# A change to a kernel

A Trainium2 kernel in raw Bass. Each change is traced through the code before it is run; then its result is given, and at the end why.

## The inputs

From the reference program:

~~~python
D_MODEL = 1024
BATCH = 1
SEQ = 1024
DEPTH = 1
BRANCH_WIDTH = D_MODEL // 2
N_BRANCH = 3
HG_HEADS = 4
HG_HEAD_DIM = BRANCH_WIDTH // HG_HEADS
HG_CHUNK = 16
S5_GROUP_CH = 16
S5_GROUPS = BRANCH_WIDTH // S5_GROUP_CH
S5_STATE = 64
RG_BLOCKS = 4
RG_BLOCK_W = BRANCH_WIDTH // RG_BLOCKS
RG_CONV = 4
RG_C = 8.0
IN_COLS = 4 * BRANCH_WIDTH + BRANCH_WIDTH + 2 * BRANCH_WIDTH + N_BRANCH * D_MODEL
N_EXPERTS = 64
N_EXPERT_GROUPS = 8
TOPK_GROUPS = 4
TOP_K = 8
EXPERT_HIDDEN = D_MODEL // 4
ROUTED_SCALE = 2.5
MOE_BLOCK = 128
DN_ALPHA = (2 * DEPTH) ** 0.25
DN_BETA = (8 * DEPTH) ** -0.25
LN_EPS = 1e-5
RMS_EPS = 1e-6
kernel_name = 'hybrid_hgrn2_s5_rglru_moe_deepnorm'
~~~

The reference program's inputs, by name, type and shape:

~~~text
x: float32 [1, 1024, 1024]
w_in: float32 [1, 1024, 6656]
b_gate: float32 [1, 3072]
hgrn_lb_logits: float32 [1, 512]
hgrn_norm_w: float32 [1, 512]
s5_a_re: float32 [1, 32, 64]
s5_a_im: float32 [1, 32, 64]
s5_b_re: float32 [1, 32, 64, 16]
s5_b_im: float32 [1, 32, 64, 16]
s5_c_re: float32 [1, 32, 16, 64]
s5_c_im: float32 [1, 32, 16, 64]
s5_d: float32 [1, 512]
s5_log_dt: float32 [1, 32]
s5_glu_w: float32 [1, 512, 512]
s5_glu_b: float32 [1, 512]
rg_conv_w: float32 [1, 4, 512]
rg_conv_b: float32 [1, 512]
rg_wa: float32 [1, 4, 128, 128]
rg_ba: float32 [1, 512]
rg_wx: float32 [1, 4, 128, 128]
rg_bx: float32 [1, 512]
rg_lambda: float32 [1, 512]
w_branch: float32 [1, 3, 512, 1024]
w_out: float32 [1, 1024, 1024]
ln1_g: float32 [1, 1024]
ln1_b: float32 [1, 1024]
router_w: float32 [1, 1024, 64]
router_bias: float32 [1, 64]
exp_w1: float32 [1, 64, 1024, 256]
exp_w3: float32 [1, 64, 1024, 256]
exp_w2: float32 [1, 64, 256, 1024]
sh_w1: float32 [1, 1024, 256]
sh_w3: float32 [1, 1024, 256]
sh_w2: float32 [1, 256, 1024]
ln2_g: float32 [1, 1024]
ln2_b: float32 [1, 1024]
~~~

## The kernel

This version passes the check below. Parts that the changes do not touch are left out, as marked.

~~~python
from contextlib import ExitStack
import numpy as np
import concourse.bass as bass
from concourse import mybir
F32 = mybir.dt.float32
BF16 = mybir.dt.bfloat16
I32 = mybir.dt.int32
F32R = mybir.dt.float32r
ALU = mybir.AluOpType
ACT = mybir.ActivationFunctionType
AX = mybir.AxisListType.X
P = 128
D = 1024
T = 1024
KD = D // P
W = 512
WT = W // P
HALF = 512
# ... lines 19 to 24 stand in the diff
SC = 8
NM = T // SC
E, TOPK, NG = 64, 8, 8
EH = 256
NH = KD * 2 * EH
# ... lines 30 to 54 left out
CV = {}
_o = 0
for _n, _k in (("lb", 4), ("nw", 4), ("glub", 4), ("convw", 16), ("convb", 4), ("ba", 4), ("bx", 4), ("lam", 4), ("bgate", 24)):
# ... lines 58 to 77 left out
def weight_source(n):
    if n < W_LAST:
        i, r = divmod(n, HEADW)
# ... lines 81 to 84 left out
def weight_used(n):
    if n < W_LAST:
        i, r = divmod(n, HEADW)
# ... lines 88 to 93 left out
def branch_used(m):
    if m < B_GB:
        i, r = divmod(m, 2)
# ... lines 97 to 99 left out
class Chain:
    def __init__(self, eng, sem):
        self.eng, self.sem, self.base, self.n = eng, sem, 0, 0
    def add(self, ins):
        self.n += 1
        ins.then_inc(self.sem, 1)
    def wait(self):
        self.eng.wait_ge(self.sem, self.base + self.n)
    def link(self, ins):
        self.add(ins)
        self.wait()
# ... lines 111 to 116 left out
def build(nc, a, out, dbg=None):
    ctx = ExitStack()
    with ctx:
        def sem(name):
            return ctx.enter_context(nc.semaphore(name))
        def sbx(stack, name, shape, dt=F32):
            return stack.enter_context(nc.sbuf_tensor(name, shape, dt))
        def sb(name, shape, dt=F32):
            return sbx(ctx, name, shape, dt)
        ps = [ctx.enter_context(nc.psum_tensor(f"ps{i}", [P, HALF], F32)) for i in range(8)]
        PB4 = ps[4:8]
        x1d = nc.dram_tensor("x1_rows", [NROW, D], F32, kind="Internal").ap()
        both = nc.dram_tensor("ffn_rows", [2 * NROW, D], F32, kind="Internal").ap()
        accd = both.rearrange("(r a) d -> a r d", a=2)
        tabd = nc.dram_tensor("places_table", [E * EROW + P, 2], F32, kind="Internal").ap()
        yBd = nc.dram_tensor("yB_kept", [P, WT, T], F32, kind="Internal").ap()
        mixd = nc.dram_tensor("mix_kept", [P, KD, T], F32, kind="Internal").ap()
# ... lines 134 to 141 stand in the diff
        sp4 = sb("sp4", [P, WT, 8])
        lb1 = sb("lb1", [P, 2, WT])
        eps = sb("eps", [P, 2])
        lay_a = ExitStack()
        ring = sbx(lay_a, "ring", [P, 6, KD, P])
# ... lines 147 to 195 left out
        qs = sbx(lay_3, "qs", [P, T])
        kk = sbx(lay_3, "kk", [P, T])
        Gd = sbx(lay_3, "Gd", [P, T])
        qF = sbx(lay_3, "qF", [P, T])
        kG = sbx(lay_3, "kG", [P, T])
        vtok = sbx(lay_3, "vtok", [P, NCH, P])
# ... lines 202 to 207 stand in the diff
        mixT = sbx(lay_4, "mixT", [P, KD, T])
        xrt = sbx(lay_4, "xrt", [P, D])
        xr = xrt[:, :]
        lay_4.close()
        lay_2.close()
# ... lines 213 to 288 left out
        at = sbx(lay_m, "at", [P, STEPS], BF16)
# ... lines 290 to 336 left out
        s_const = sem("constants_built")
        s_pool = sem("pool_chain")
# ... lines 339 to 378 left out
        h_q = sem("head_q_ready")
        h_k = sem("head_k_F_ready")
        h_F = sem("head_F_level")
        h_G = sem("head_G_level")
        h_qF = sem("head_qF_ready")
# ... lines 384 to 389 stand in the diff
        h_o = sem("head_output_done")
        g_mix = sem("gate_mixed")
        s_wo = sem("w_out_loaded")
        s_ln1 = sem("ln1_router_bias_ln2_loaded")
        s_xr = sem("x_rows_loaded")
# ... lines 395 to 475 left out
        H13 = (slice(0, NH // 2), slice(NH // 2, NH))
        W2 = slice(NH, NW)
# ... lines 478 to 483 left out
        def tail_sp(sp):
# ... lines 485 to 489 left out
            def weights(o, slot, part):
                src = a["experts"][o] if isinstance(o, int) else a["experts"][bass.ds(o, 1)].rearrange("o p n -> (o p) n")
                for cols in ((W2,) if part else H13):
                    sp.dma_start(wraw[slot][:, cols], src[:, cols]).then_inc((w_h, w_o)[part][slot], 16)
# ... lines 494 to 502 left out
            for t in range(KD):
# ... lines 504 to 508 left out
                if t == 0:
# ... lines 510 to 512 left out
                    for part in range(2):
                        weights(0, 0, part)
# ... lines 515 to 585 left out
        def tail_pool(pool, ch):
# ... lines 587 to 591 left out
            for k in range(2):
                for q in range(4):
                    r = slice(q * TRASH // 4, (q + 1) * TRASH // 4)
# ... lines 595 to 632 left out
            def named_gather(c):
# ... lines 634 to 636 left out
                ch.link(g.tensor_copy(ix[:, c % 2:c % 2 + 1], slt[:, c, 0:1]))
# ... lines 638 to 685 left out
            for c in range(SHB, SHB + 4):
                named_gather(c)
                if c == SHB + 1:
                    ch.link(g.tensor_copy(ixo[:], slt[:, OVC, 0:1]))
# ... lines 690 to 698 left out
        def tail_pe(pe):
            mm, tr = nc.tensor.matmul, nc.tensor.transpose
            def project_out(t, h):
# ... lines 702 to 706 left out
                cols = slice(h * HALF, (h + 1) * HALF)
                for k in range(KD):
                    if t == 0 and h == 0:
                        pe.wait_ge(s_wol, k + 1)
                    for n, (p, q) in enumerate(((1, 1), (1, 0), (0, 1))):
                        ins = mm(ps[b][:], m[p][:, k], (woutr, woh)[q][:, k, cols], start=k == 0 and n == 0, stop=k == KD - 1 and n == 2)
                ins.then_inc(k_full[b], 1)
            def turn_x1(t):
                pe.wait_ge(s_x1, t + 1)
                pe.wait_ge(s_x1T, t)
                for k in range(KD):
                    ins = tr(ps[4 + k // 4][:, (k % 4) * P:(k % 4 + 1) * P], x1[:, t % 2, k * P:(k + 1) * P], ident[:])
                ins.then_inc(s_xtr, 1)
            def logits(t):
# ... lines 721 to 724 left out
                for k in range(KD):
                    ins = mm(o, x1T[:, k, :], rwt[:, k, :], start=k == 0, stop=k == KD - 1)
                ins.then_inc(s_lg, 1)
            def places(k):
                pe.wait_ge(s_sel, 2 * k + 1)
                for t in (2 * k, 2 * k + 1):
                    o = ps[7][:, t * E:(t + 1) * E] if k < 3 else ps[5][:, PLC + (t - 6) * E:PLC + (t - 5) * E]
                    ins = mm(o, before[:], selb[:, t], start=True, stop=t == 0)
                    for t2 in range(t):
                        ins = mm(o, ones_b[:], selb[:, t2], start=False, stop=t2 == t - 1)
                if k == 3:
                    for t in range(KD):
                        mm(ps[5][:, E:2 * E], ones_b[:], selb[:, t], start=t == 0, stop=t == KD - 1)
                    for t in range(KD):
                        ins = mm(ps[5][:, 2 * E:2 * E + 1], selb[:, t:t + 2].rearrange("p t e -> p (t e)"), ones_b[:, 0:1],
# ... lines 740 to 752 left out
            def turn(k, gathered, c16, c):
# ... lines 754 to 758 left out
                for q in range(KD):
                    ins = tr(ps[q // 4][:, (q % 4) * P:(q % 4 + 1) * P], rows[:, k, q * P:(q + 1) * P], ident[:])
                ins.then_inc(e_T, 1)
            def product(o, left, slot, c0, first, last):
                for n, (x, w) in enumerate(((1, whi), (1, wlo), (0, whi))):
                    ins = mm(o, left(x), w[slot][:, c0:c0 + HALF], start=first and n == 0, stop=last and n == 2)
# ... lines 765 to 777 left out
            def turn_hidden(c, u):
# ... lines 779 to 781 left out
                for q in range(2):
                    ins = tr(ps[4][:, q * P:(q + 1) * P], hm[:, u, q * P:(q + 1) * P], ident[:])
# ... lines 784 to 794 left out
            def turn_overflow(n, turned):
# ... lines 796 to 798 left out
                for q in range(KD):
                    ins = tr(ps[q // 4][:, (q % 4) * P:(q % 4 + 1) * P], xgo[:, q * P:(q + 1) * P], ident[:])
                ins.then_inc(e_oT, 1)
            def tiles():
                return [(t, slice(t * OVR, (t + 1) * OVR)) for t in range(4)]
            def overflow_hidden(i, j):
# ... lines 805 to 809 left out
                for q in range(0, KD, 2):
                    for t, rows in tiles():
                        k, c0 = q + t % 2, t // 2 * EH
                        ins = mm(ps[5][rows, 0:EH], xoT[:, k, (j - 2) * OVR:(j - 1) * OVR],
                                 wraw[slot][:, k * 2 * EH + c0:k * 2 * EH + c0 + EH], start=q == 0, stop=q == KD - 2)
                ins.then_inc(e_oH, 1)
            def overflow_sums(i, j):
                pe.wait_ge(e_oP, i * 4 + (j - 1 + ONE))
                for q in range(2):
                    ins = mm(ps[5][:, EH + q * 2 * OVR:EH + (q + 1) * 2 * OVR], hpart[:, q * P:(q + 1) * P],
                             fold[:, :, :].rearrange("p n r -> p (n r)"), start=True, stop=True)
                ins.then_inc(e_oS, 1)
            def overflow_output(i, j):
# ... lines 823 to 828 left out
                for q in range(2):
                    for t, rows in tiles():
                        c0 = NH + q * D + t * (D // 4)
                        ins = mm(ps[4][rows, EH:2 * EH], hto[:, q], wraw[slot][:, c0:c0 + D // 4], start=q == 0, stop=q == 1)
                ins.then_inc(e_oY, 1)
            def count_ranks():
                pe.wait_ge(s_marks, 1)
                mm(ps[5][:, RNK:RNK + E], ones_b[0:E], above[0:E], start=True, stop=True).then_inc(s_sums, 1)
            def order_steps():
                pe.wait_ge(s_marks, 2)
                mm(ps[5][:, ORD:ORD + E], own_b[0:E], at[0:E, 0:E], start=True, stop=True)
                mm(ps[5][:, ORD + E:ORD + STEPS], ones_b[0:E], at[0:E, E:STEPS], start=True, stop=True)
                mm(ps[5][:, ROW:ROW + 2], at[0:E, 0:P], rows_b[0:E], start=True, stop=True)
                mm(ps[5][0:E, ROW + 2:ROW + 3], ao[0:E], rows_b[0:E, 0:1], start=True, stop=True).then_inc(s_sums, 1)
# ... lines 843 to 953 left out
        def tail_act(act, ch):
# ... lines 955 to 980 left out
            def deviation(t):
                act.wait_ge(s_var, t + 1)
                A(mv[:, 2:3], mv[:, 1:2], ACT.Sqrt, bias=eps[:, 0:1]).then_inc(s_std, 1)
# ... lines 984 to 1140 left out
            def moments(t):
# ... lines 1142 to 1145 left out
                ch.wait()
# ... lines 1147 to 1150 left out
                ch.wait()
                ch.link(A(p[:, 4:5], p[:, 2:3], ACT.Identity, bias=p[:, 3:4]))
                A(m[:, 2:3], p[:, 4:5], ACT.Sqrt, bias=eps[:, 0:1], scale=1.0 / D).then_inc(s_std, 1)
            for t in range(KD):
# ... lines 1155 to 1157 left out
                else:
                    act.wait_ge(s_var, KD + t + 1 - len([n for n in ACT_MOMENTS if n < t]))
                    A(m[:, 2:3], m[:, 1:2], ACT.Sqrt, bias=eps[:, 0:1]).then_inc(s_std, 1)
# ... lines 1161 to 1164 left out
        def tail_dve(dve, ch):
            V = nc.vector
            tt, ts, stt = V.tensor_tensor, V.tensor_scalar, V.scalar_tensor_tensor
            L, N = ch.link, ch.add
            bc = lambda x, shape: x.broadcast_to(shape)
            def layernorm(x, st, m, gb, var, std, done, t):
                for h in range(2):
                    N(V.bn_stats(st[:, h, :], x[:, h * HALF:(h + 1) * HALF]))
                ch.wait()
# ... lines 1174 to 1179 left out
            def normalised(t, between):
# ... lines 1181 to 1186 left out
                for h in range(2):
# ... lines 1188 to 1190 left out
                    stt(x[:, cols], xr[:, cols], ALPHA, ps[b][:], ALU.mult, ALU.add).then_inc(k_free[b], 1)
# ... lines 1192 to 1195 left out
                ch.wait()
# ... lines 1197 to 1203 left out
            def select(k):
# ... lines 1205 to 1212 left out
                ch.wait()
# ... lines 1214 to 1217 left out
                L(tt(g2[:], g2[:], bc(tri[:].unsqueeze(1), [P, 2, NG, NG]), ALU.mult))
# ... lines 1219 to 1221 left out
                N(tt(v4(ma), v4(bi), bc(gc[:, 1].unsqueeze(3), [P, 2, NG, 8]), ALU.mult))
                L(ts(gc[:, 2], gc[:, 1], BIG, -BIG, ALU.mult, ALU.add))
                L(tt(v4(ma), v4(ma), bc(gc[:, 2].unsqueeze(3), [P, 2, NG, 8]), ALU.add))
                for t in range(2):
                    N(V.max(m8[:, t, :], ma[:, t, :]))
                ch.wait()
                for t in range(2):
                    N(V.match_replace(out=mr[:, t, :], in_to_replace=m8[:, t, :], in_values=ma[:, t, :], imm_value=-3 * BIG))
                ch.wait()
                ts(selb[:, 2 * k:2 * k + 2], mr[:], -2 * BIG, None, ALU.is_lt).then_inc(s_sel, 1)
                for t in range(2):
                    N(stt(wt[:, t], mr[:, t], -2 * BIG, sc[:, t0 + t], ALU.is_lt, ALU.mult, accum_out=den[:, t:t + 1]))
                ch.wait()
                L(V.reciprocal(den[:], den[:]))
                for t in range(2):
                    N(ts(wt[:, t], wt[:, t], den[:, t:t + 1], 2.5, ALU.mult, ALU.mult))
                ch.wait()
            def weigh(t):
                spent = [x.rearrange("p t a b -> p (t a b)") for x in (g1[:], g2[:], top2[:])] + [ma[:].rearrange("p t e -> p (t e)")]
                for j in range(TOPK):
                    N(stt(spent[j // 2][:, j % 2 * E:(j % 2 + 1) * E], key[:, t % 2], k8[:, t % 2, j:j + 1], wt[:, t % 2],
                          ALU.is_equal, ALU.mult, accum_out=tokw[:, t, j, 1:2]))
                ch.wait()
            def name_places(k):
                dve.wait_ge(s_pos, k + 1)
                pos = (ps[7][:, 2 * k * E:(2 * k + 2) * E] if k < 3 else ps[5][:, PLC:PLC + 2 * E]).rearrange("p (t e) -> p t e", t=2)
                tt(key[:], pos, bc(row0[:].unsqueeze(1), [P, 2, E]), ALU.add).then_inc(s_sel, 1)
# ... lines 1249 to 1252 left out
                ch.wait()
# ... lines 1254 to 1262 left out
            def mark():
                dve.wait_ge(s_tw, 10)
                L(V.tensor_copy(N_, ps[5][:, E:2 * E + 1]))
                L(stt(K_, N_, float(E), tie[:], ALU.mult, ALU.add))
# ... lines 1267 to 1273 left out
                N(V.tensor_reduce(pick[:], ident[:, 0:4 * (BIGB + 1)].rearrange("p (c q) -> p c q", q=4), AX, ALU.add))
                L(V.tensor_reduce(part4[:], ident[:, :].rearrange("p (c q) -> p q c", q=4), AX, ALU.add))
            def rank():
# ... lines 1277 to 1286 left out
                N(tt(D0[:, 0:E - 1], M_[:, 1:E], ident[:, 0:E - 1], ALU.mult))
# ... lines 1288 to 1297 left out
                N(stt(last(D0), ident[:, E - 1:E], 2.0 * E * 16, last(D0), ALU.mult, ALU.add))
# ... lines 1299 to 1301 left out
                N(V.tensor_tensor_scan(row(END), ones[:, 0:E], row(LB), 0.0, ALU.mult, ALU.add))
                N(ts(at[:, 0:E], cnt[:, 0:E], last(S_), None, ALU.is_equal))
                L(stt(last(D0), last(LB), -4.0, last(D0), ALU.mult, ALU.add))
                N(ts(rows_b[:, 1:2], last(D0), float(RS), None, ALU.add))
                N(V.tensor_copy(rows_b[:, 0:1], own[:, 0:1]))
                L(tt(row(X_), row(END), ident[:, 0:E], ALU.mult))
# ... lines 1308 to 1314 left out
            def order():
# ... lines 1316 to 1321 left out
                L(stt(name[:, 5:6], ps[5][:, ROW:ROW + 1], name[:, 2:3], name[:, 4:5], ALU.mult, ALU.add))
                L(ts(idx4[:], cnt[:, 0:4], name[:, 5:6], None, ALU.add))
                dve.sem_inc(s_ord, 1)
            def place_overflow():
                dve.wait_ge(s_scat, 16 * (KD * TOPK + 5))
                L(tt(tabX[0:E], bc(tabO.unsqueeze(2), [E, 2, 4, OVR]), bc(part4[0:E].unsqueeze(1).unsqueeze(3), [E, 2, 4, OVR]), ALU.mult))
# ... lines 1328 to 1347 left out
            def rowsT_low(k, t):
                dve.wait_ge(e_Te, t)
                for b in range(2):
                    r = slice(4 * b, 4 * b + 4)
# ... lines 1352 to 1366 left out
            def last_rows(i):
                dve.sem_inc(go, 1)
                for k, j in enumerate(PLACED):
# ... lines 1370 to 1372 left out
            def last_places(i, k):
                dve.wait_ge(e_H, i * BODY + (LASTB + SHB - 1))
                tt(where[:, k], bc(cnt[:, 0:P].unsqueeze(1), [P, KD, P]), bc(dest[:, k, 0:KD].unsqueeze(2), [P, KD, P]),
# ... lines 1376 to 1381 left out
            def rows_low(i, j):
                for h in range(2):
                    cols = slice(h * HALF, (h + 1) * HALF)
                    dve.wait_ge(s_mh, KD + h + 1)
                    tt(yl[:, 0, cols], yo[:, j % 2, cols], rows_high(0)[:, cols].bitcast(F32), ALU.subtract).then_inc(s_ml, 1)
            def scaled_low(j):
                k = len(PLACED) - 1
                for h in range(2):
                    cols = slice(h * HALF, (h + 1) * HALF)
                    dve.wait_ge(s_mh, KD + 2 * k + h + 1)
                    stt(yl[:, k, cols], ps[6 + h][:], wx[:, j % 2:j % 2 + 1], rows_high(k)[:, cols].bitcast(F32), ALU.mult, ALU.subtract).then_inc(s_ml, 1)
# ... lines 1393 to 1441 left out
            blocks = ident[:, :].rearrange("p (j r) -> p j r", j=4)
            for c in range(2, SHB - 2):
# ... lines 1444 to 1451 left out
                else:
# ... lines 1453 to 1455 left out
                    L(V.tensor_copy(spread, bc(blocks.unsqueeze(2), [P, 4, 4, OVR])))
# ... lines 1457 to 1523 left out
            for t in range(KD + 1):
                if t < KD and t not in ACT_MOMENTS:
# ... lines 1526 to 1528 left out
                    ch.wait()
                    V.bn_aggr(fmv[:, t, 0:2], fst[:, t % 2].rearrange("p a b -> p (a b)")).then_inc(s_var, 1)
                if t >= 1:
                    m, x = fmv[:, t - 1], fr[:, t - 1, 0]
                    dve.wait_ge(s_std, KD + t)
                    L(V.reciprocal(m[:, 3:4], m[:, 2:3]))
                    for h in range(2):
                        cols = slice(h * HALF, (h + 1) * HALF)
                        ins = stt(x[:, cols], ps[2 * ((t - 1) % 4) + h][:], m[:, 0:1], ln2[:, 0, cols], ALU.subtract, ALU.mult)
# ... lines 1538 to 1540 left out
                    ch.wait()
                    dve.wait_ge(f_free, t)
                    stt(x, x, m[:, 3:4], ln2[:, 1], ALU.mult, ALU.add).then_inc(f_y, 1)
# ... lines 1544 to 1561 left out
        def _(sp):
# ... lines 1563 to 1597 left out
            for half in range(2):
# ... lines 1599 to 1601 left out
                if half == 0:
# ... lines 1603 to 1605 left out
                    for s, t in enumerate((T_F, T_Q, T_G, T_V)):
# ... lines 1607 to 1655 left out
        def _(pool):
# ... lines 1657 to 1659 left out
            ch.add(g.memset(ident[:], 0.0))
            ch.add(g.memset(before[:], 1.0))
            ch.add(g.memset(ones[:], 1.0))
            ch.add(g.memset(avg[:], 1.0 / P))
            ch.add(g.memset(mask[:], 1.0))
            ch.add(g.memset(eps[:, 0:1], LN_EPS))
            ch.add(g.memset(eps[:, 1:2], RMS_EPS))
            ch.link(g.memset(Tg, 0.0))
            ch.add(g.affine_select(out=ident[:], in_=ident[:], compare_op=ALU.not_equal, fill=1.0, base=0,
# ... lines 1669 to 1675 stand in the diff
                ch.link(g.affine_select(out=m, in_=m, compare_op=ALU.is_ge, fill=0.0, base=0,
                                        pattern=[[-2 * h, nb], [0, h]], channel_multiplier=1))
# ... lines 1678 to 1685 stand in the diff
                for n, h in enumerate(LEVELS):
                    Gv, Fv = (x[:, :].rearrange("p (b j) -> p b j", j=2 * h) for x in (Gd, Fd))
                    nb = T // (2 * h)
                    pool.wait_ge(h_F, i * 7 + (n + 1))
                    g.tensor_tensor(Gv[:, :, 0:h], Gv[:, :, 0:h], Fv[:, :, 2 * h - 1:2 * h].broadcast_to([P, nb, h]),
                                    ALU.mult).then_inc(h_G, 1)
                    pool.wait_ge(h_G, i * 7 + (n + 1))
                    pool.wait_ge(h_lvl, i * 8 + (n + 2))
                    if 0 < n < len(LEVELS) - 1:
                        kv, Gw, Kw = (x[:, :].rearrange("p (b j) -> p b j", j=4 * h)[:, :, 0:2 * h] for x in (kk, Gd, kG))
                        g.tensor_tensor(Kw, kv, Gw, ALU.mult).then_inc(h_kG, 1)
                    else:
# ... lines 1698 to 1703 stand in the diff
        @block.tensor
        def _(pe):
            mm, tr = nc.tensor.matmul, nc.tensor.transpose
            for one in (h_pe, e_hT, e_Y, e_oS, e_oY):
                pe.sem_inc(one, ONE)
            def claim(b, n):
                pe.wait_ge(k_free[b], n)
            def chunks(slot, nw, h, b, n):
                if h == 0:
                    pe.wait_ge(w_full[slot], nw)
                claim(b, n)
                for k in range(KD):
                    ins = mm(ps[b][:], ring[:, slot, k, :], xT[:, k, h * HALF:(h + 1) * HALF], start=k == 0, stop=k == KD - 1)
# ... lines 1717 to 1719 left out
            def project(slot, nw, h, b, n):
                for _ in chunks(slot, nw, h, b, n):
                    pass
            for q in range(4):
                pe.wait_ge(s_x[q], 16)
                for k in (2 * q, 2 * q + 1):
                    for t in range(2):
                        if k == 0:
                            pe.wait_ge(w_full[t], 16)
                        for h in range(2):
                            ins = mm(ps[2 * t + h][:], ring[:, t, k, :], xT[:, k, h * HALF:(h + 1) * HALF], start=k == 0, stop=k == KD - 1)
# ... lines 1731 to 1735 left out
            pe.wait_ge(s_const, 1)
            rgw = ring[:, 4].rearrange("p (a j) c -> p a j c", a=2)
            def rg_gates(j):
# ... lines 1739 to 1743 left out
                for m in range(2):
                    for h in range(2):
                        ins = mm(ps[4 + 2 * m + h][:], rgw[:, m, j, :], xcs[j][:, h * HALF:(h + 1) * HALF], start=True, stop=True)
# ... lines 1747 to 1749 left out
            for j in range(WT):
                rg_gates(j)
                for s in (2 * j, 2 * j + 1):
                    claim(s % 4, U_SU + s // 4)
                    for k in range(KD):
                        ins = mm(ps[s % 4][:], xT[:, k, s::SC], ring[:, 0:4, k, :], start=k == 0, stop=k == KD - 1)
# ... lines 1756 to 1758 left out
            def s5_half(half):
# ... lines 1760 to 1766 left out
                for q in range(2 * HP):
                    ins = tr(PB4[q // 4][:, (q % 4) * P:(q % 4 + 1) * P], u_tok[:, lo + q].rearrange("p s c -> p (s c)"), ident[:])
# ... lines 1769 to 1772 left out
                for part, src in ((0, InR), (1, InI)):
                    for q in range(HP):
                        ins = tr(PB4[2 * part + q // 4][:, (q % 4) * P:(q % 4 + 1) * P], src[:, q].rearrange("p s c -> p (s c)"), ident[:])
# ... lines 1776 to 1779 left out
                for q in range(2 * HP):
                    r = slice(NS * (q % 2), NS * (q % 2) + NS)
                    o = by_rows(q)[0:CH]
                    mm(o, Bb[r, 0, HP * half + q // 2, :], OutR[r, q // 2, 0:SC, :], start=True, stop=False)
                    ins = mm(o, Bb[r, 1, HP * half + q // 2, :], OutI[r, q // 2, 0:SC, :], start=False, stop=True)
# ... lines 1785 to 1787 left out
                for part in range(2):
                    for q in range(2 * HP):
                        o = PB4[2 * part + q // 8][NS * (q % 2):NS * (q % 2) + NS, (q // 2 % 4) * P:(q // 2 % 4 + 1) * P]
                        ins = mm(o, InT[:, part, q // 2, NS * (q % 2):NS * (q % 2) + NS], uT[:, q, :], start=True, stop=True)
# ... lines 1792 to 1795 left out
                for q in range(2 * HP):
                    r = slice(NS * (q % 2), NS * (q % 2) + NS)
                    o = by_rows(q)
                    mm(o, uT[:, q, :], Tg[:, q, :], start=True, stop=False)
                    mm(o, Hs[r, 0, q // 2, :], OutR[r, q // 2, 1:SC + 1, :], start=False, stop=False)
                    ins = mm(o, Hs[r, 1, q // 2, :], OutI[r, q // 2, 1:SC + 1, :], start=False, stop=True)
# ... lines 1802 to 1811 left out
            for half in range(2):
                for n, step in enumerate(s5_half(half)):
                    for _ in range(PB_CHUNKS[half][n]):
                        next(products)
            def turn_y(cj):
# ... lines 1817 to 1821 left out
                for s in range(SC):
                    ins = tr(PB4[2 * (cj % 2) + s // 4][:, (s % 4) * P:(s % 4 + 1) * P], ytok[:, s, cj * P:(cj + 1) * P], ident[:])
# ... lines 1824 to 1837 left out
            for e in range(WT):
                if e >= 2:
                    pe.wait_ge(s_glua, e - 1)
                for h in range(2):
                    for k in range(WT):
                        ins = mm(PB4[2 * (e % 2) + h][:], glu[:, k, e * P:(e + 1) * P], yT[:, k, h * HALF:(h + 1) * HALF],
                                 start=k == 0, stop=k == WT - 1)
                ins.then_inc(s_pe5, 1)
            def three(o, w, x, first, last):
                for n, (p, q) in enumerate(((1, 1), (1, 0), (0, 1))):
                    ins = mm(o, w[p], x[q], start=first and n == 0, stop=last and n == 2)
                return ins
            def x_product(w, h, b, n):
# ... lines 1851 to 1853 left out
                cols = slice(h * HALF, (h + 1) * HALF)
# ... lines 1855 to 1857 left out
            def branch(m, h, y, n):
# ... lines 1859 to 1861 left out
                cols = slice(h * HALF, (h + 1) * HALF)
# ... lines 1863 to 1866 left out
            def head(i, sched, last):
                for step in sched:
                    if step[0] in "wbyPR":
                        continue
                    if step == "V":
                        pe.wait_ge(k_free[3], i * 4 + (U_HL - 2))
                        pe.wait_ge(h_ev, i * 4 + ONE)
                        for n in range(NCH):
                            ins = tr(ps[4 + n // 4][:, (n % 4) * P:(n % 4 + 1) * P], vN[:, n * P:(n + 1) * P], ident[:])
                        ins.then_inc(h_pe, 1)
                    elif step[0] == "L":
                        l = int(step[1])
                        if l == 0:
# ... lines 1880 to 1888 stand in the diff
                            if l > 1:
# ... lines 1890 to 1898 stand in the diff
                        pe.wait_ge(h_kG, i * 7 + 7 + ONE)
                        for n in range(NCH):
                            ins = tr(ps[4 + n // 4][:, (n % 4) * P:(n % 4 + 1) * P], kG[:, n * P:(n + 1) * P], ident[:])
                        ins.then_inc(h_pe, 1)
                    elif step == "KV":
                        pe.wait_ge(h_ev, i * 4 + 2 + ONE)
                        for n in range(NCH - 1):
                            ins = mm(ps[4 + n // 4][:, (n % 4) * P:(n % 4 + 1) * P], kGt[:, n, :], vtok[:, n, :], start=True, stop=True)
                        ins.then_inc(h_pe, 1)
                    elif step == "O":
# ... lines 1909 to 1911 left out
                        for n in range(NCH):
                            o = ps[6 + n // 4][:, (n % 4) * P:(n % 4 + 1) * P]
                            ins = mm(o, vtok[:, n, :], St[:, n * P:(n + 1) * P], start=True, stop=n == 0)
                            if n:
                                ins = mm(o, Sall[:, n, :], qF[:, n * P:(n + 1) * P], start=False, stop=True)
# ... lines 1917 to 1922 left out
                    elif step == "M":
                        pe.wait_ge(h_ev, i * 4 + 3 + ONE)
                        for h in range(2):
                            ins = mm(ps[4 + h][:], avg[:], tmp[:, h * HALF:(h + 1) * HALF], start=True, stop=True)
# ... lines 1927 to 1943 left out
            for m, (y, w0, b0, u) in enumerate((((yU, yV), W_GB, B_GB, U_GB), ((yAl, yU), W_GA, B_GA, U_GA))):
# ... lines 1945 to 1953 left out
        def _(act):
# ... lines 1955 to 1976 left out
            def rg_gates(j):
# ... lines 1978 to 1981 left out
                for h in range(2):
                    ins = A(r[:, h * HALF:(h + 1) * HALF], PB4[h][:], ACT.Sigmoid, bias=chan[:, CV["ba"] + j:CV["ba"] + j + 1])
                ins.then_inc(s_rgact, 1)
                for h in range(2):
                    ins = A(i[:, h * HALF:(h + 1) * HALF], PB4[2 + h][:], ACT.Sigmoid, bias=chan[:, CV["bx"] + j:CV["bx"] + j + 1])
# ... lines 1987 to 1990 left out
                A(q, r, ACT.Sqrt).then_inc(s_rgsq, 1)
# ... lines 1992 to 2033 left out
            for half in range(2):
                for n, step in enumerate(s5_half(half)):
# ... lines 2036 to 2072 left out
            def gate(h, n, j, before, branch):
                act.wait_ge(g_mix, before * 2 + ONE)
                act.wait_ge(s_mixs, 16 * 2 * min(before, KD))
                evac(sig[:, h, :], h, n, ACT.Sigmoid, bias=chan[:, CV["bgate"] + KD * branch + j:CV["bgate"] + KD * branch + j + 1])
            def silus(i):
# ... lines 2078 to 2081 left out
                A(qs[:], qN, ACT.Silu).then_inc(h_q, 1)
# ... lines 2083 to 2085 left out
            def head(i, sched, last):
                for step in sched:
# ... lines 2088 to 2094 left out
                    elif step == "KT":
                        act.wait_ge(h_pe, i * 5 + 2 + ONE)
                        act.wait_ge(h_qF, i * 8 + 8 + ONE)
                        for b in range(2):
                            ins = A(tmp[:, b * HALF:(b + 1) * HALF], ps[4 + b][:], ACT.Copy)
                        ins.then_inc(h_ev, 1)
                    elif step == "O":
                        act.wait_ge(h_pe, i * 5 + 4 + ONE)
                        for b in range(2):
                            ins = A(tmp[:, b * HALF:(b + 1) * HALF], ps[6 + b][:], ACT.Square)
                        ins.then_inc(h_ev, 1)
# ... lines 2106 to 2112 stand in the diff
                        head_evac("fqgv".index(step[0]), int(step[1]), b, i * 4 + (U_HL + k), i)
                    elif step[0] == "G":
                        b, k = use(step, last)
                        t = i * 2 + int(step[1])
                        gate(int(step[2]), i * 4 + (U_HL + k), t, t, 2)
# ... lines 2118 to 2132 left out
            for e in range(WT):
# ... lines 2134 to 2140 left out
                for h in range(2):
                    ins = A(glut[:, e, h * HALF:(h + 1) * HALF], PB4[2 * (e % 2) + h][:], ACT.Sigmoid,
                            bias=chan[:, CV["glub"] + e:CV["glub"] + e + 1])
# ... lines 2144 to 2147 left out
            for m, (br, w0, b0, u) in enumerate(((1, W_GB, B_GB, U_GB), (0, W_GA, B_GA, U_GA))):
# ... lines 2149 to 2162 left out
        def _(dve):
            V = nc.vector
            tt, ts, stt = V.tensor_tensor, V.tensor_scalar, V.scalar_tensor_tensor
# ... lines 2166 to 2168 left out
            L = ch.link
# ... lines 2170 to 2178 left out
            L(V.reciprocal(w2, w))
# ... lines 2180 to 2186 left out
            L(stt(acc, acc, 2.0, sp4[:, :, 7], ALU.mult, ALU.add))
# ... lines 2188 to 2201 left out
            L(stt(p(TH), p(T0), -TP1, p(TH), ALU.mult, ALU.add))
            L(stt(p(TH), p(T0), -TP2, p(TH), ALU.mult, ALU.add))
            L(stt(p(TH), p(T0), -TP3, p(TH), ALU.mult, ALU.add))
# ... lines 2205 to 2214 left out
            def bc(x, shape):
                return x.broadcast_to(shape)
# ... lines 2217 to 2224 left out
            def pwr(dst, src, n, by):
                b3 = [P, n, GP]
                fr, fi = (bc(pt[:, x + by:x + by + 1, :], b3) for x in (UR, UI))
# ... lines 2228 to 2241 left out
            N(V.reciprocal(p(DEN), p(DEN)))
# ... lines 2243 to 2251 left out
            qr, qi = (bc(p(x).unsqueeze(2), sh) for x in (QR, QI))
# ... lines 2253 to 2255 left out
            def tables_out(half):
                gs = slice(HP * half, HP * half + HP)
                sh = [P, HP, 9, CH]
                pr, pi = (bc(view(x, 9, gs).unsqueeze(3), sh) for x in (PR, PIM))
                cr, ci = (bc(s5w[:, x, gs].unsqueeze(2), sh) for x in (2, 3))
                t = scr[:, 0:HP * 9 * CH].rearrange("p (g j c) -> p g j c", g=HP, j=9)
                for g in range(HP):
                    q = slice(g, g + 1)
                    N(tt(OutR[:, g], cr[:, g], pr[:, g], ALU.mult))
                    N(tt(t[:, g], ci[:, g], pi[:, g], ALU.mult))
                ch.wait()
# ... lines 2267 to 2270 left out
                ch.wait()
                ins = stt(OutI[:].rearrange("p g j c -> p (g j c)"), OutI[:].rearrange("p g j c -> p (g j c)"), -1.0,
# ... lines 2273 to 2278 left out
            def tables_in(half):
                gs = slice(HP * half, HP * half + HP)
                sh = [P, HP, SC, CH]
                pr, pi = (bc(view(x, SC, gs).unsqueeze(3), sh) for x in (PRR, PIR))
                br, bi = (bc(Bb[:, x, gs].unsqueeze(2), sh) for x in (0, 1))
                t = R8[:].rearrange("p g m -> p (g m)").rearrange("p (g s c) -> p g s c", g=HP, s=SC)
                for o, (x0, x1), op in ((InR, (pr, pi), ALU.subtract), (InI, (pi, pr), ALU.add)):
# ... lines 2286 to 2288 left out
                    ch.wait()
# ... lines 2290 to 2292 left out
            def tables_e(half):
                gs = slice(HP * half, HP * half + HP)
# ... lines 2295 to 2299 left out
                while n < NM:
                    sh = [P, HP, n]
                    cr, ci = (bc(pt[:, x, gs].unsqueeze(2), sh) for x in (CR, CI))
# ... lines 2303 to 2312 left out
                L(V.tensor_copy(R8[:], bc(pt[:, RJ + 8, gs].unsqueeze(2), [P, HP, NM])))
                L(V.memset(R8[:, :, 0:1], 0.0))
            def conv(j):
# ... lines 2316 to 2324 left out
                for k in (2, 1, 0):
                    d = 3 - k
                    ins = stt(o[:, d:T], rgx[:, j, 0:T - d], tap(k), o[:, d:T], ALU.mult, ALU.add)
                    L(ins) if k else ins.then_inc(s_conv, 1)
            def recur(j):
# ... lines 2330 to 2340 left out
                L(V.reciprocal(r, r))
                L(stt(q, q, 2.0, r, ALU.mult, ALU.mult))
# ... lines 2343 to 2360 left out
            def s5_half(half):
                dve.wait_ge(s_pe5, 5 * half + 4)
                for b in range(2):
                    gs = slice(4 * b, 4 * b + 4)
# ... lines 2365 to 2390 left out
                L(tt(u_tok[:, g0:g0 + 2 * HP], u_tok[:, g0:g0 + 2 * HP], bc(d[:, g0:g0 + 2 * HP].unsqueeze(2), [P, 2 * HP, SC, CH]), ALU.mult))
# ... lines 2392 to 2422 left out
            odd = lambda x, h: x[:, :].rearrange("p (b j) -> p b j", j=2 * h)[:, :, h:2 * h]
            def decays(i):
# ... lines 2425 to 2430 left out
                ts(kk[:], Fd[:], -1.0, 1.0, ALU.mult, ALU.add).then_inc(h_k, 1)
            def first_level(i):
# ... lines 2433 to 2435 left out
                tt(qF[:, 0:HALF].rearrange("p (b j) -> p b j", j=1), odd(qs, 1), odd(Fd, 1), ALU.mult).then_inc(h_qF, 1)
# ... lines 2437 to 2456 left out
            def head(i, sched, last):
                K = i * 8
                for step in sched:
# ... lines 2460 to 2462 left out
                    elif step[0] == "L":
                        l = int(step[1])
                        if l < 7:
                            h = LEVELS[l]
                            Fv = Fd[:, :].rearrange("p (b j) -> p b j", j=2 * h)
                            dve.wait_ge(h_G, i * 7 + (l + 1))
                            ins = tt(Fv[:, :, h:], Fv[:, :, h:], bc(Fv[:, :, h - 1:h], [P, T // (2 * h), h]), ALU.mult)
                            if l < 6:
# ... lines 2471 to 2473 left out
                                if l > 0:
                                    dve.wait_ge(h_lvl, K + (l + 1))
                                qc = qF[:, ((l + 1) % 2) * HALF:((l + 1) % 2 + 1) * HALF].rearrange("p (b j) -> p b j", j=h2)
                                tt(qc, odd(qs, h2), odd(Fd, h2), ALU.mult).then_inc(h_qF, 1)
                            else:
# ... lines 2479 to 2497 stand in the diff
                        dve.wait_ge(h_pe, i * 5 + 3 + ONE)
                        for n in range(NCH - 1):
                            kv = ps[4 + n // 4][:, (n % 4) * P:(n % 4 + 1) * P]
                            if n == 0:
                                L(V.tensor_copy(Sall[:, 1], kv))
                            else:
                                ins = stt(Sall[:, n + 1], Sall[:, n], Fd[:, n * C + C - 1:n * C + C], kv, ALU.mult, ALU.add)
# ... lines 2505 to 2514 stand in the diff
                        tt(dyn(yA, i), tmp[:], dyn(yA, i), ALU.mult).then_inc(h_o, 1)
                    elif step[0] == "B":
                        b, k = use(step, last)
                        t = i * 2 + int(step[1])
# ... lines 2519 to 2539 left out
            for m, (w0, b0, u) in enumerate(((W_GB, B_GB, U_GB), (W_GA, B_GA, U_GA))):
# ... lines 2541 to 2563 left out
def _layout(i):
    f = lambda n: np.asarray(i[n])
    ch = lambda n, k: f(n)[0].reshape(k, P).T
# ... lines 2567 to 2569 left out
    for e, (w1, w3, w2) in enumerate([(f("sh_w1"), f("sh_w3"), f("sh_w2")), (f("exp_w1")[0], f("exp_w3")[0], f("exp_w2")[0])]):
# ... lines 2571 to 2610 left out
~~~

## The check

Each version is built for the chip and then run in the instruction-level simulator with its race detector on. The run must end, and the outputs must be finite and agree with the reference within bounds. A version can fail by a data race, a semaphore race, a deadlock, NaN or inf, wrong values, a read of memory that it has not written, or a refusal by the build. The simulator fills memory that was never written with NaN and refuses most reads of bytes that still belong to an earlier tile.

## Change 1, to the kernel above

~~~diff
--- before.py
+++ after.py
@@ -19,6 +19,9 @@
 C = 128
 NCH = T // C
 LEVELS = [1, 2, 4, 8, 16, 32, 64]
+SUB = 32
+NSUB = T // SUB
+INNER = 5
 G, NS, CH = 32, 64, 16
 GP = G // 2
 HP = GP // 2
@@ -134,8 +137,9 @@
         ident = sb("ident", [P, P])
         ones = sb("ones", [P, P])
         avg = sb("avg", [P, P])
-        mask = sb("mask", [P, len(LEVELS), C // 2], BF16)
-        diag = sb("diag", [P, C], BF16)
+        mask = sb("mask", [P, INNER, C // 2], BF16)
+        mask_sub = sb("mask_sub", [P, INNER, SUB // 2], BF16)
+        diag_sub = sb("diag_sub", [P, SUB], BF16)
         ones_b = sb("ones_b", [P, P], BF16)
         before = sb("before", [P, P], BF16)
         chan = sb("chan", [P, NCV])
@@ -202,6 +206,8 @@
         tmp = sbx(lay_3, "tmp", [P, T])
         St = sbx(lay_3, "St", [P, T])
         kGt = tmp[:, :].rearrange("p (n d) -> p n d", n=NCH)
+        Sd = tmp[:, HALF:HALF + NCH * SUB]
+        Stn = St[:, :].rearrange("p (n t) -> p n t", n=NCH)
         Sall = kG[:, :].rearrange("p (n d) -> p n d", n=NCH)
         lay_3.close()
         lay_4 = ExitStack()
@@ -384,6 +390,7 @@
         h_kG = sem("head_kG_ready")
         h_lvl = sem("level_products")
         h_lfree = sem("level_bank_free")
+        h_z = sem("scores_zeroed")
         h_pe = sem("head_pe_steps")
         h_ev = sem("head_act_evacs")
         h_S = sem("states_ready")
@@ -1669,7 +1676,7 @@
                                    pattern=[[-1, P]], channel_multiplier=1))
             ch.add(g.affine_select(out=before[:], in_=before[:], compare_op=ALU.is_gt, fill=0.0, base=0,
                                    pattern=[[1, P]], channel_multiplier=-1))
-            for n, h in enumerate(LEVELS):
+            for n, h in enumerate(LEVELS[:INNER]):
                 m = mask[:, n].rearrange("p (b j) -> p b j", j=h)
                 nb = C // (2 * h)
                 ch.wait()
@@ -1678,8 +1685,14 @@
                 ch.add(g.affine_select(out=m, in_=m, compare_op=ALU.is_ge, fill=0.0, base=h - 1,
                                        pattern=[[2 * h, nb], [0, h]], channel_multiplier=-1))
             ch.wait()
-            ch.add(g.tensor_copy(ones_b[:], ones[:]))
-            g.tensor_copy(diag[:], ident[:]).then_inc(s_const, 1)
+            ch.link(g.tensor_copy(ones_b[:], ones[:]))
+            for q in range(P // SUB):
+                r = slice(q * SUB, (q + 1) * SUB)
+                ch.link(g.tensor_copy(mask_sub[r], mask[r, :, q * SUB // 2:(q + 1) * SUB // 2]))
+                ins = g.tensor_copy(diag_sub[r], ident[r, r])
+                if q < P // SUB - 1:
+                    ch.link(ins)
+            ins.then_inc(s_const, 1)
             def head(i):
                 pool.wait_ge(h_kG, i * 7 + ONE)
                 ch.link(g.memset(Gd[:], 1.0))
@@ -1698,6 +1711,7 @@
                         g.tensor_tensor(kG[:], kk[:], Gd[:], ALU.mult).then_inc(h_kG, 1)
                     pool.wait_ge(h_kG, i * 7 + (n + 1) + ONE)
             pool.wait_ge(s_yB, WT)
+            g.memset(St[:], 0.0).then_inc(h_z, 1)
             for i in range(WT):
                 head(i)
             tail_pool(pool, ch)
@@ -1880,9 +1894,10 @@
                             pe.wait_ge(h_ev, i * 4 + 1 + ONE)
                             pe.wait_ge(h_k, i + 1)
                             pe.wait_ge(h_q, i + 1)
-                            for n in range(NCH):
-                                ins = mm(ps[4 + n // 4][:, (n % 4) * P:(n % 4 + 1) * P], kk[:, n * P:(n + 1) * P], qs[:, n * P:(n + 1) * P],
-                                         start=True, stop=True)
+                            for b in range(NSUB):
+                                n, q = divmod(b, P // SUB)
+                                ins = mm(ps[4][q * SUB:(q + 1) * SUB, n * SUB:(n + 1) * SUB], kk[:, b * SUB:(b + 1) * SUB],
+                                         qs[:, b * SUB:(b + 1) * SUB], start=True, stop=True)
                         else:
                             pe.wait_ge(h_lfree, i * 8 + max(1, l - 1))
                             pe.wait_ge(h_qF, i * 8 + l + ONE)
@@ -1890,9 +1905,22 @@
                                 pe.wait_ge(h_kG, i * 7 + (l - 1) + ONE)
                             left = kk if l == 1 else kG
                             qc = qF[:, ((l - 1) % 2) * HALF:((l - 1) % 2 + 1) * HALF]
-                            for n in range(NCH):
-                                ins = mm(ps[4 + l % 2][:, n * 64:(n + 1) * 64], left[:, n * P:(n + 1) * P], qc[:, n * 64:(n + 1) * 64],
-                                         start=True, stop=True)
+                            o = ps[4 + l % 2]
+                            if l <= INNER:
+                                w = SUB // 2
+                                for b in range(NSUB):
+                                    n, q = divmod(b, P // SUB)
+                                    ins = mm(o[q * SUB:(q + 1) * SUB, n * w:(n + 1) * w], left[:, b * SUB:(b + 1) * SUB],
+                                             qc[:, b * w:(b + 1) * w], start=True, stop=True)
+                            elif l == 6:
+                                for b in range(2 * NCH):
+                                    n, q = divmod(b, 2)
+                                    ins = mm(o[q * 64:q * 64 + SUB, n * SUB:(n + 1) * SUB], left[:, b * 64:b * 64 + SUB],
+                                             qc[:, b * SUB:(b + 1) * SUB], start=True, stop=True)
+                            else:
+                                for n in range(NCH):
+                                    ins = mm(o[0:64, n * 64:(n + 1) * 64], left[:, n * P:n * P + 64], qc[:, n * 64:(n + 1) * 64],
+                                             start=True, stop=True)
                         ins.then_inc(h_lvl, 1)
                     elif step == "KT":
                         pe.wait_ge(h_lfree, i * 8 + 8)
@@ -2106,7 +2134,7 @@
                     elif step == "M":
                         act.wait_ge(h_pe, i * 5 + 5 + ONE)
                         for b in range(2):
-                            ins = A(St[:, b * HALF:(b + 1) * HALF], ps[4 + b][:], ACT.Sqrt, bias=eps[:, 1:2])
+                            ins = A(tmp[:, b * HALF:(b + 1) * HALF], ps[4 + b][:], ACT.Sqrt, bias=eps[:, 1:2])
                         ins.then_inc(h_ev, 1)
                     elif step[0] in "fqgv":
                         b, k = use(step, last)
@@ -2479,19 +2507,33 @@
                                 L(ins)
                         dve.wait_ge(h_lvl, K + (l + 1))
                         if l == 0:
-                            for b in range(2):
-                                v = lambda x: x.rearrange("p (n t) -> p n t", n=4)
-                                ins = tt(v(St[:, b * HALF:(b + 1) * HALF]), v(ps[4 + b][:]), bc(diag[:, :].unsqueeze(1), [P, 4, C]), ALU.mult)
-                                if b == 0:
-                                    N(ins)
-                            ins.then_inc(h_lfree, 1)
+                            v = lambda x: x.rearrange("p (n t) -> p n t", n=NCH)
+                            tt(v(Sd), v(ps[4][:, 0:NCH * SUB]), bc(diag_sub[:, :].unsqueeze(1), [P, NCH, SUB]), ALU.mult).then_inc(h_lfree, 1)
                             dve.wait_ge(h_lfree, K + 1)
-                        else:
+                        elif l <= INNER:
                             h = LEVELS[l - 1]
                             v = lambda x: x.rearrange("p (n t) -> p n t", n=NCH)
-                            tt(v(tmp[:, 0:HALF]), v(ps[4 + l % 2][:]), bc(mask[:, l - 1].unsqueeze(1), [P, NCH, C // 2]), ALU.mult).then_inc(h_lfree, 1)
+                            part = tmp[:, 0:NCH * SUB // 2]
+                            tt(v(part), v(ps[4 + l % 2][:, 0:NCH * SUB // 2]), bc(mask_sub[:, l - 1].unsqueeze(1), [P, NCH, SUB // 2]),
+                               ALU.mult).then_inc(h_lfree, 1)
                             dve.wait_ge(h_lfree, K + (l + 1))
-                            L(tt(odd(St, h), odd(St, h), tmp[:, 0:HALF].rearrange("p (b j) -> p b j", j=h), ALU.add))
+                            L(tt(odd(Sd, h), odd(Sd, h), part.rearrange("p (b j) -> p b j", j=h), ALU.add))
+                            if l == INNER:
+                                dve.wait_ge(h_z, 1)
+                                for q in range(P // SUB):
+                                    r = slice(q * SUB, (q + 1) * SUB)
+                                    N(V.tensor_copy(Stn[r, :, r], Sd[r].rearrange("p (n t) -> p n t", n=NCH)))
+                                ch.wait()
+                        elif l == 6:
+                            for q in (0, 2):
+                                r = slice(q * SUB, (q + 1) * SUB)
+                                ins = V.tensor_copy(Stn[r, :, (q + 1) * SUB:(q + 2) * SUB], ps[4][r, 0:NCH * SUB].rearrange("p (n t) -> p n t", n=NCH))
+                                if q == 0:
+                                    L(ins)
+                            ins.then_inc(h_lfree, 1)
+                        else:
+                            V.tensor_copy(Stn[0:64, :, 64:P], ps[5][0:64, :].rearrange("p (n t) -> p n t", n=NCH)).then_inc(h_lfree, 1)
+                            dve.wait_ge(h_lfree, K + 8)
                         if l == 7:
                             tt(qF[:], qs[:], Fd[:], ALU.mult).then_inc(h_qF, 1)
                     elif step == "KV":
@@ -2505,10 +2547,10 @@
                                 L(ins) if n < NCH - 2 else ins.then_inc(h_S, 1)
                     elif step == "R":
                         dve.wait_ge(h_ev, i * 4 + 4 + ONE)
-                        L(V.reciprocal(St[:], St[:]))
+                        L(V.reciprocal(tmp[:], tmp[:]))
                         nw = chan[:, CV["nw"] + i:CV["nw"] + i + 1] if isinstance(i, int) else chan[:, bass.ds(i + CV["nw"], 1)]
                         for b in range(2):
-                            ins = stt(tmp[:, b * HALF:(b + 1) * HALF], ps[6 + b][:], nw, St[:, b * HALF:(b + 1) * HALF], ALU.mult, ALU.mult)
+                            ins = stt(tmp[:, b * HALF:(b + 1) * HALF], ps[6 + b][:], nw, tmp[:, b * HALF:(b + 1) * HALF], ALU.mult, ALU.mult)
                             N(ins)
                         ch.wait()
                         dve.wait_ge(h_q, i * 2 + 2)
~~~

### Trace

1. The hunks in order.
- Constants SUB=32, NSUB=32, INNER=5.
- `mask` shrinks to 5 levels; `diag` goes; `mask_sub` [128,5,16] and `diag_sub` [128,32] are new.
- Views `Sd = tmp[:, 512:768]` and `Stn` (St as [128,8,128]); semaphore `h_z`.
- Pool: mask loop over 5 levels; four quadrant copies; `s_const` moves to the last one; one `memset(St)` increments `h_z`.
- PE level 0: 32 matmuls 32x32 into ps[4] only. Levels 1..5: 32 matmuls into ps[4+l%2]; level 6: 16; level 7: 8.
- ACT "M": Sqrt writes `tmp` instead of `St`.
- DVE levels: sums in `Sd`, copies into `Stn`. DVE "R": reciprocal and product in place on `tmp`.

2. Pool constants. The `ch.wait()` before `ones_b` covers the masks and `ident`. For q=0: `mask_sub[0:32] <- mask[0:32,:,0:16]`; q=3: `mask[96:128,:,48:64]`, `ident[96:128,96:128]`. Input and output use the same partitions, all in SBUF. Every copy is linked except the last, which carries `s_const`, so that increment follows all the others. The copies are complete before `s_const` moves.

3. Are the PE operands legal? b=0: out ps[4][0:32,0:32]; b=13: n=3, q=1, out [32:64,96:128]; b=31: n=7, q=3, out [96:128,224:256]. The stationary operand has 128 partitions and 32 columns. The Trainium skill, "TensorE: Matmul & The Clock Gate", states that the output's start partition gives the column tile, at 0/32/64/96. The Trainium skill, "PSUM — Partial Sum Buffer", lets column tiles share a bank and warns against different row tiles; here every contraction starts at partition 0 with K=128, one row tile. Level 6 writes partitions 0:32 and 64:96, level 7 writes 0:64. Each matmul has start=True and stop=True, so cleared bits never meet an accumulation, and data of other columns stays.

4. Does DVE read only written PSUM? Level 0 writes columns 0:256 on all four quadrants and reads `ps[4][:, 0:256]`. Levels 1..5 write and read 0:128. Level 6 reads r=0:32 and 64:96, columns 0:256, both written. Level 7 reads `ps[5][0:64, :]`, 8x64=512 columns written. The ranges coincide.

5. Values, levels 1..5. `qc` holds the odd halves compacted: tokens 32b..32b+31 give columns 16b..16b+15 for h up to 16. Old score for chunk n, key p, column j: mask nonzero only where p//(2h) equals j//h, that is within the 32-block, j in 16q..16q+15, which is the slice in `mask_sub`. `odd(Sd,h)` for h=16: 8 groups of 32, upper 16, 128 elements, matching `part` as (n,16). For h=1: 128 groups of 2, element n*16+j lands at column n*32+2j+1. The shapes and positions agree. The copy `Stn[r,:,r]` puts the [32,8,32] blocks on the diagonal.

6. Values, levels 6 and 7. h=32: the old mask with base=0 and base=h-1 keeps 0 <= p-64b <= 31, and holds ones. New b=5: n=2, q=1, keys 320:352 (chunk 2, rows 64:96), `qc[:,160:192]` = tokens 352:384 (chunk 2, columns 96:128); DVE q=2 writes `Stn[64:96,:,96:128]`. h=64: keys 0:64 against columns 64:128. Old `odd(St,h)` added these onto zeros from the diagonal product, so a copy gives the same value. `kG` at level 6 (Pool n=4, h=16) refreshes the first 32 of every 64 columns, and at level 7 the first 64 of every 128: exactly the columns `left` now reads.

7. Does the lower triangle of St stay zero? Covered blocks: (0,0),(0,1),(0,2),(0,3),(1,1),(1,2),(1,3),(2,2),(2,3),(3,3). The other six come from the memset. The former writers of whole St, the level-0 product, the Sqrt and the reciprocal, now write `tmp`. Heads 1..3 overwrite each upper block, so no printed line dirties the zeros.

8. Memset ordering. Readers and writers of St follow `dve.wait_ge(h_z, 1)` at l=5 of head 0; PE "O" follows "KT", which waits `h_lfree >= i*8+8`, incremented after that wait. Could the memset hit bytes an earlier layout still uses? It sits after `pool.wait_ge(s_yB, WT)`, the same gate as the next instruction `memset(Gd)` of lay_3. What St's bytes held before, and what `s_yB` covers, stands in lines left out. The next Pool instruction writes Gd, disjoint from St.

9. `h_lfree` counts per head: l=0 one, l=1..5 five, l=6 one, l=7 one: 8, matching `i*8+8`. PE level l waits `i*8+max(1,l-1)`: level 2 (ps[4]) needs the level-0 read, level 3 (ps[5]) value 2, level 7 (ps[5]) value 6, the level-5 read. Level 6 waits value 5, the level-4 read of ps[4]. At l=6 the first copy is linked, the second increments, so value 7 covers both. Head 3 ends at 32. One incrementer, fixed order.

10. DVE same-engine order. l=0 write of `Sd` is waited by `h_lfree >= K+1`. `part` at l is waited before the add; the add is linked before the next `part` write. At l=5 the linked add precedes the four copies, which write disjoint partitions and end in `ch.wait()`. l=6 and l=7 write disjoint blocks; `wait_ge(h_lfree, K+8)` closes them. In `tt`, one input is PSUM; in the add both SBUF inputs start at partition 0.

11. `Sd` write at level 0 into `tmp[:,512:768]`: does it race the previous head? The last users are DVE's own: the "R" products, closed by `ch.wait()`, then `tt(yA, tmp, yA).then_inc(h_o)`, a read. The old first `tmp` write came at level 1, the new one at level 0. The level-0 write waits `h_lvl >= K+1`, from PE work of the next head. Whether an `h_o` wait lies on that path is in lines left out; both instructions run on DVE's strict FIFO queue, read first. This stays a small risk.

12. ACT "KT" writes all of `tmp` after `h_pe >= i*5+2+ONE`, which follows `h_lfree >= i*8+8`, after the linked `Sd` copies. `Sd` is dead by then.

13. ACT "M" now writes `tmp`. PE "M" reads `tmp` after `h_ev >= i*4+3+ONE`; ACT waits `h_pe >= i*5+5+ONE`, the fifth PE step (V, KT, KV, O, M). The increment line is left out, but the same wait guarded the ps[4], ps[5] read, so it marks both matmuls complete, and with them their `tmp` reads. DVE "R" waits `h_ev >= i*4+4+ONE`, links the reciprocal, and runs exact in-place products on disjoint halves.

14. St across heads. The first write moves from l=0 to l=5 of head i+1; PE "O" of head i is complete before ACT's Square, which precedes "R" through `h_ev`, and "R" was already ahead of the old level-0 write of St. PE "V" into ps[4], ps[5] and level 1 into ps[5] keep their waits; level 0 no longer touches ps[5]. SBUF shrinks: 256 B and 256 B freed, 224 B added.

15. Weighing. Values, counts and PSUM ranges agree. The riskiest new accesses are the Sqrt into `tmp`, closed by `act.wait_ge(h_pe, i * 5 + 5 + ONE)`, and the copies into zeroed St, closed by `dve.wait_ge(h_z, 1)`. Residual doubt lies in the memset's reuse of older bytes and the level-0 `Sd` write, both resting partly on omitted lines. The forecast is a pass.

Verdict before the run: it passes the check (chance of passing: 77 in 100).

### Result

The version passed the check. It also gave the right result on a Trainium2 chip.

## Why change 1 passed

A near version failed with a data race:

~~~text
RaceCondition: Serialization hazard (Pool instruction with Q7 core 2 reading SBUF partitions 32-47 then Pool instruction with Q7 core 0 reading SBUF partitions 32-47): the earlier instruction is Pool instruction #26 and engine Pool is only synchronized with Pool instructions through #25 when the current instruction issues; two Q7 cores both reading, or both writing, the same 16 SBUF partitions at the same time can corrupt data and hang the Pool engine (seen on trn2 hardware). Make the Pool engine wait for the earlier instruction's completion before it issues the current one.
Earlier instruction:
[cut]
~~~

From that version to this one:

~~~diff
--- before.py
+++ after.py
@@ -1686,11 +1686,11 @@
                                        pattern=[[2 * h, nb], [0, h]], channel_multiplier=-1))
             ch.wait()
-            ch.add(g.tensor_copy(ones_b[:], ones[:]))
+            ch.link(g.tensor_copy(ones_b[:], ones[:]))
             for q in range(P // SUB):
                 r = slice(q * SUB, (q + 1) * SUB)
-                ch.add(g.tensor_copy(mask_sub[r], mask[r, :, q * SUB // 2:(q + 1) * SUB // 2]))
+                ch.link(g.tensor_copy(mask_sub[r], mask[r, :, q * SUB // 2:(q + 1) * SUB // 2]))
                 ins = g.tensor_copy(diag_sub[r], ident[r, r])
                 if q < P // SUB - 1:
-                    ch.add(ins)
+                    ch.link(ins)
             ins.then_inc(s_const, 1)
             def head(i):
~~~

The most fragile place is the Pool loop that builds `mask_sub` and `diag_sub` quadrant by quadrant. In a Pool compute instruction the Q7 cores are counted from the operand's start partition. The full-width copy `ones_b[:] <- ones[:]` reads partitions 32-47 with core 2; the q=1 copies, on `r = 32:64`, read them with core 0.

The near version issued these copies with `ch.add`, which increments without waiting. Its message names this pattern: core 2, then core 0, "reading SBUF partitions 32-47", the earlier being Pool instruction #26 with Pool synchronized only through #25. The names are cut, but the code fixes the pair. After the `ch.wait()`, the `ones_b` copy is the first instruction and the only one that reads partitions 32-47 with core 2, and the q=1 `mask_sub` copy is the first to read them with core 0.

The deciding rule comes from the message: two Q7 cores both reading, or both writing, the same 16 partitions at once can corrupt data and hang Pool. It goes by partitions, so separate tensors do not help. The Trainium skill, "GPSIMD Engine Reference", adds that consecutive Pool instructions are no barrier between cores.

`ch.link(g.tensor_copy(ones_b[:], ones[:]))` waits for completion before any offset copy issues. The q=0 links would cover it as well, since `Chain.wait` counts every earlier `add`; the run shows only that the three links together remove the fault. The old copies needed no such wait: both started at partition 0, with one core map. Whether the links inside the loop are needed too is not run; those copies either share a start partition or use disjoint quadrants.

The trace in hindsight. Step 1 counts "four quadrant copies", but the loop issues eight, two per quadrant. Step 2 held the deciding fact, "Every copy is linked except the last", but used it only to order `s_const`; it never tested the shifted core map of the offset copies, and step 15 ranked other accesses as riskiest. The unlinked q=3 copy, and what separates it from the next full-width Pool instruction, went unexamined. Steps 8, 11 and 13 rested on left-out lines (`s_yB`, an `h_o` wait, the "M" increment). The race detector reported nothing for the St memset, the level-0 `Sd` write or the Sqrt into `tmp`; the chip run also gave the right result, which shows values, not ordering on every schedule.

To carry over. When a change adds Pool instructions on a partition slice that does not start at 0, count the Q7 cores from each operand's start partition. Check that a completion wait separates any two Pool instructions in which different cores both read, or both write, the same 16 partitions, even in different tensors.
